# A change to a kernel

A Trainium2 kernel in Tile. Each change is traced through the code before it is run; then its result is given, and at the end why.

## The inputs

From the reference program:

~~~python
D_MODEL = 1024
BATCH = 1
SEQ = 256
DEPTH = 1
ATTN_HEADS = 8
HEAD_DIM = D_MODEL // 16
ATTN_WIDTH = ATTN_HEADS * HEAD_DIM
ROPE_DIM = HEAD_DIM // 4
ROPE_THETA = 500000.0
MOBA_BLOCK = 256
MOBA_TOP_K = 3
QUERY_CHUNK = 64
POOL_WINDOWS = (2, 4, 8, 16)
POOL_GROUPS = len(POOL_WINDOWS)
POOL_WIDTH = D_MODEL // 2
POOL_GROUP_DIM = POOL_WIDTH // POOL_GROUPS
N_BRANCHES = 2
IN_WIDTH = 3 * ATTN_WIDTH + POOL_WIDTH + N_BRANCHES * D_MODEL
D_FF = 2816
CONV_WIDTH = 3
EPS = 1e-6
NEG_INF = -1e30
kernel_name = "hybrid_moba_pool_convffn"
_drawn_inputs = setup_inputs
def setup_inputs(seed: int = 0) -> dict:
    key = jax.random.key(seed)
    ks = jax.random.split(key, 17)
    L = DEPTH
    f32 = jnp.float32
    def nrm(k, shape, scale):
        return jax.random.normal(k, shape, f32) * scale
    return {
        "x": nrm(ks[0], (BATCH, SEQ, D_MODEL), 1.0),
        "norm_mix_g": 1.0 + nrm(ks[1], (L, D_MODEL), 0.02),
        "w_in": nrm(ks[2], (L, D_MODEL, IN_WIDTH), D_MODEL ** -0.5),
        "b_gate": nrm(ks[3], (L, N_BRANCHES * D_MODEL), 0.1),
        "q_norm_g": 1.0 + nrm(ks[4], (L, HEAD_DIM), 0.02),
        "k_norm_g": 1.0 + nrm(ks[5], (L, HEAD_DIM), 0.02),
        "w_pool": nrm(ks[6], (L, POOL_GROUPS, POOL_GROUP_DIM, POOL_GROUP_DIM), POOL_GROUP_DIM ** -0.5),
        "pool_scale": 1.0 + nrm(ks[7], (L, POOL_WIDTH), 0.1),
        "w_branch_attn": nrm(ks[8], (L, ATTN_WIDTH, D_MODEL), ATTN_WIDTH ** -0.5),
        "w_branch_pool": nrm(ks[9], (L, POOL_WIDTH, D_MODEL), POOL_WIDTH ** -0.5),
        "w_out": nrm(ks[10], (L, D_MODEL, D_MODEL), D_MODEL ** -0.5),
        "norm_ffn_g": 1.0 + nrm(ks[11], (L, D_MODEL), 0.02),
        "w_up": nrm(ks[12], (L, D_MODEL, 2 * D_FF), D_MODEL ** -0.5),
        "conv_w": nrm(ks[13], (L, CONV_WIDTH, 2 * D_FF), CONV_WIDTH ** -0.5),
        "conv_b": nrm(ks[14], (L, 2 * D_FF), 0.02),
        "w_down": nrm(ks[15], (L, D_FF, D_MODEL), D_FF ** -0.5),
    }
def setup_inputs(seed=0):
    import zlib
    import numpy as np
    out = dict(_drawn_inputs(seed))
    spreads = {}
    factors = {'norm_mix_g': 4.839,
     'b_gate': 3.091,
     'q_norm_g': 8.0,
     'k_norm_g': 8.0,
     'norm_ffn_g': 4.003,
     'conv_b': 4.211}
    for name, (base, spread) in spreads.items():
        noise = np.random.default_rng([zlib.crc32(name.encode()), seed]).standard_normal(out[name].shape)
        drawn = base * np.exp(spread * noise) if base else spread * noise
        out[name] = __import__('jax').numpy.asarray(drawn.astype(out[name].dtype))
    for name, factor in factors.items():
        out[name] = (out[name] * factor).astype(out[name].dtype)
    return out
~~~

## The kernel

This version passes the check below. Lines that stand in the diff are not repeated here, as marked.

~~~python
from contextlib import ExitStack
import concourse.bass as bass
import concourse.tile as tile
from concourse import mybir
from concourse.masks import make_identity
from concourse._compat import with_exitstack
F32 = mybir.dt.float32
F32R = mybir.dt.float32r
AF = mybir.ActivationFunctionType
ALU = mybir.AluOpType
AX = mybir.AxisListType
P = 128
S = 256
NT = S // P
D = 1024
KD = D // P
H = 8
DH = 64
AW = H * DH
KA = AW // P
PW = 512
NG = 4
WINDOWS = (2, 4, 8, 16)
FF = 2816
KF = FF // P
ROPE = 16
HALF = ROPE // 2
EPS = 1e-6
NEG = -1e30
CH = 2048
C_FFN = 0
C_BG = C_FFN + KD
C_PS = C_BG + 2 * KD
C_CW = C_PS + NG
C_CB = C_CW + 3 * 2 * KF
C_QG = C_CB + 2 * KF
C_KG = C_QG + DH
C_COS = C_KG + DH
# ... lines 39 to 44 stand in the diff
    nc = tc.nc
    const = ctx.enter_context(tc.tile_pool(name="const", bufs=1))
    raw_p = ctx.enter_context(tc.tile_pool(name="raw", bufs=4))
    whi_p = ctx.enter_context(tc.tile_pool(name="whi", bufs=4))
    wlo_p = ctx.enter_context(tc.tile_pool(name="wlo", bufs=4))
# ... lines 50 to 93 stand in the diff
    nc.gpsimd.memset(mask, 0.0)
    nc.gpsimd.affine_select(out=mask[:, 1:3, :], in_=mask[:, 1:3, :], compare_op=ALU.is_ge, fill=NEG,
                            base=0, pattern=[[0, 2], [-1, P]], channel_multiplier=1)
# ... lines 97 to 158 stand in the diff
        ss = tmp.tile([P, H], F32, tag="ss", name=f"ss_{name}{t}")
        nc.vector.tensor_reduce(ss, q2, axis=AX.X, op=ALU.add)
# ... lines 161 to 177 stand in the diff
        flat = qg.rearrange("p h d -> p (h d)")
# ... lines 179 to 196 stand in the diff
        for k in range(KD):
            sl = slice(k * 256 + c * P, k * 256 + (c + 1) * P)
            mm3(ps[:, 0:S], (hi[:, sl], lo[:, sl]), (xhi[:, k, :], xlo[:, k, :]), k == 0, k == KD - 1)
        return ps
    poolh = act.tile([P, NG, S], F32R, tag="poolh", name="poolh")
    pooll = act.tile([P, NG, S], F32R, tag="pooll", name="pooll")
    PAD = 16
    def pool_group(g, ps):
        w = WINDOWS[g]
        u = tmp.tile([P, PAD + S], F32, tag="pu", name=f"pu{g}")
        nc.gpsimd.memset(u[:, 0:PAD], 0.0)
        nc.vector.tensor_tensor(u[:, PAD:], ps[:, 0:S], R1, ALU.mult)
        cur, step = u, 1
        while step < w:
            nxt = tmp.tile([P, PAD + S], F32, tag=f"pw{step % 3}", bufs=2, name=f"pw{g}_{step}")
# ... lines 212 to 240 stand in the diff
            rows = slice(j * DH, (j + 1) * DH)
            nc.tensor.matmul(ps[:, j, 0:S], qT[rows, hp, P:S], kT[rows, hp, :], start=True, stop=True)
            nc.tensor.matmul(ps[:, j, S:S + P], qT[rows, hp, 0:P], kT[rows, hp, 0:P], start=True, stop=True)
        sm = tmp.tile([P, 2, 3 * P], F32, tag="sm", name=f"sm{hp}")
        nc.vector.tensor_tensor(sm, ps[:, :, 0:3 * P],
                                mask.rearrange("p a b -> p (a b)")[:, None, :].to_broadcast([P, 2, 3 * P]), ALU.add)
        mx = tmp.tile([P, 2, 2], F32, tag="mx", name=f"mx{hp}")
        nc.vector.tensor_reduce(mx[:, 1, :], sm[:, :, 0:S], axis=AX.X, op=ALU.max)
        nc.vector.tensor_reduce(mx[:, 0, :], sm[:, :, S:3 * P], axis=AX.X, op=ALU.max)
        nc.vector.tensor_scalar(mx, mx, -(DH ** -0.5), None, op0=ALU.mult)
# ... lines 251 to 269 stand in the diff
            h = 2 * hp + j
            cs = slice(h * DH, (h + 1) * DH)
            nc.tensor.matmul(pov[:, 0, j, :], pT[:, j, S:3 * P], vn[:, 0, cs], start=True, stop=True)
            nc.tensor.matmul(pov[:, 1, j, :], pT[:, j, 0:P], vn[:, 0, cs], start=True, stop=False)
# ... lines 274 to 309 stand in the diff
        for k in range(4):
# ... lines 311 to 406 stand in the diff
def _layout(np, x, norm_mix_g, w_in, b_gate, q_norm_g, k_norm_g, w_pool, pool_scale, w_branch_attn,
            w_branch_pool, w_out, norm_ffn_g, w_up, conv_w, conv_b, w_down):
    def cols(v):
        return v.reshape(-1, P).T
    def every(v):
        return np.broadcast_to(v.reshape(1, -1), (P, v.size))
    w_in = w_in[0]
    wqkv = _tiles(np, w_in[:, :3 * AW], 512).reshape(3, P, 2, CH).transpose(0, 2, 1, 3).reshape(6, P, CH)
    wpg = _tiles(np, w_in[:, 3 * AW:], 256).reshape(-1, P, CH)
    up = w_up[0].reshape(D, 2, KF, P).transpose(0, 2, 1, 3).reshape(D, 2 * FF)
    f = np.float32
    inv = np.power(f(500000.0), -(np.arange(HALF, dtype=f) / f(HALF))).astype(f)
    ang = np.arange(S, dtype=f)[:, None] * inv[None, :]
    cos, sin = np.cos(ang).astype(f), np.sin(ang).astype(f)
    cc = np.concatenate([cos, cos], 1).reshape(NT, P, ROPE).transpose(1, 0, 2).reshape(P, -1)
    ss = np.concatenate([-sin, sin], 1).reshape(NT, P, ROPE).transpose(1, 0, 2).reshape(P, -1)
    par = np.concatenate([cols(norm_ffn_g[0]), cols(b_gate[0]), cols(pool_scale[0]),
                          cols(conv_w[0]), cols(conv_b[0]),
                          every(q_norm_g[0]), every(k_norm_g[0]), cc, ss], axis=1)
    return {
        "xT": x[0].T.reshape(KD, P, S).transpose(1, 0, 2),
        "gmix": cols(norm_mix_g[0]),
        "par": par,
        "wqkv": wqkv,
        "wpg": wpg,
        "wpool": w_pool[0].transpose(1, 0, 2).reshape(P, NG * P),
        "wba": _tiles(np, w_branch_attn[0], 512).reshape(2, P, CH),
        "wbp": _tiles(np, w_branch_pool[0], 512).reshape(2, P, CH),
        "wout": _tiles(np, w_out[0], 256).reshape(4, P, CH),
        "wup": _tiles(np, up, 256).reshape(KF, P, CH),
        "wdn": w_down[0].reshape(KF // 2, 2, P, D).transpose(0, 2, 1, 3).reshape(KF // 2, P, CH),
    }
def kernel(**inputs):
    import numpy as np
    import concourse.bacc as bacc
    from concourse.bass_utils import run_bass_kernel_spmd
    nc = bacc.Bacc("TRN2", target_bir_lowering=False, num_devices=1)
    arrays, args = {}, []
    for name, a in _layout(np, **{k: np.asarray(v) for k, v in inputs.items()}).items():
        a = np.ascontiguousarray(a)
        arrays[f"in_{name}"] = a
        args.append(nc.dram_tensor(f"in_{name}", a.shape, mybir.dt.from_np(a.dtype), kind="ExternalInput").ap())
    args.append(nc.dram_tensor("out_T", (P, KD, S), F32, kind="ExternalOutput").ap())
    with tile.TileContext(nc) as tc:
        hybrid_layer_kernel(tc, *args)
    r = run_bass_kernel_spmd(nc, [arrays], core_ids=[0])
    got = r.results[0]["out_T"]
    return np.ascontiguousarray(got.transpose(2, 1, 0).reshape(1, S, D))
~~~

## The check

Each version is built for the chip and then run in the instruction-level simulator with its race detector on. The run must end, and the outputs must be finite and agree with the reference within bounds. A version can fail by a data race, a semaphore race, a deadlock, NaN or inf, wrong values, a read of memory that it has not written, or a refusal by the build. The simulator fills memory that was never written with NaN and refuses most reads of bytes that still belong to an earlier tile. Tile gives a tile its slot at its first write; tiles of one tag take their slots in the order in which the code first writes them, while other ready work may be reordered; a deadlock over slots is found when the kernel is built.

## Change 1, to the kernel above

~~~diff
--- before.py
+++ after.py
@@ -39,6 +39,7 @@
 C_SIN = C_COS + NT * ROPE
 C_END = C_SIN + NT * ROPE
 LAG = 3
+WARM = 12
 @with_exitstack
 def hybrid_layer_kernel(ctx: ExitStack, tc: tile.TileContext, xT_d, gmix_d, par_d, wqkv_d, wpg_d,
                         wpool_d, wba_d, wbp_d, wout_d, wup_d, wdn_d, out_d):
@@ -50,44 +51,100 @@
     act = ctx.enter_context(tc.tile_pool(name="act", bufs=1))
     mm = ctx.enter_context(tc.tile_pool(name="mm", bufs=4, space=bass.MemoryType.PSUM))
     ps2 = ctx.enter_context(tc.tile_pool(name="ps2", bufs=2, space=bass.MemoryType.PSUM))
+    mixer = ExitStack()
+    tmp = mixer.enter_context(tc.tile_pool(name="tmp", bufs=2))
     def bank(name):
         return mm.tile([P, 512], F32, tag="mm", name=name)
-    def split(hi, lo, src, scale=None):
+    def high(hi, src, scale=1.0):
+        nc.scalar.activation(hi, src, AF.Copy, scale=scale)
+    def low(lo, hi, src, scale=None):
         if scale is None:
-            nc.scalar.activation(hi, src, AF.Copy)
             nc.vector.tensor_tensor(lo, src, hi.bitcast(F32), ALU.subtract)
         else:
-            nc.scalar.activation(hi, src, AF.Copy, scale=scale)
             nc.vector.scalar_tensor_tensor(lo, src, scale, hi.bitcast(F32), ALU.mult, ALU.subtract)
-    def weights(src, name, parts=1, shape=None, n=CH):
-        raw = raw_p.tile([P, CH], F32, tag="raw", name=f"raw_{name}")
-        hi = whi_p.tile([P, CH], F32R, tag="whi", name=f"hi_{name}")
-        lo = wlo_p.tile([P, CH], F32R, tag="wlo", name=f"lo_{name}")
-        step = n // parts
-        for i in range(parts):
-            sl = slice(i * step, (i + 1) * step)
-            nc.sync.dma_start(out=raw[:, sl], in_=src[:, sl])
-        for i in range(parts):
-            sl = slice(i * step, (i + 1) * step)
-            split(hi[:, sl], lo[:, sl], raw[:, sl])
-        return hi, lo
     def mm3(out, st, mv, start, stop, **kw):
         (sh, sl), (mh, ml) = st, mv
         nc.tensor.matmul(out, sh, mh, start=start, stop=False, **kw)
         nc.tensor.matmul(out, sh, ml, start=False, stop=False, **kw)
         nc.tensor.matmul(out, sl, mh, start=False, stop=stop, **kw)
-    mixer = ExitStack()
-    tmp = mixer.enter_context(tc.tile_pool(name="tmp", bufs=2))
+    order = [("q", wqkv_d[c]) for c in range(2)] + [("k", wqkv_d[2 + c]) for c in range(2)]
+    order += [("v", wqkv_d[4 + c]) for c in range(2)] + [("p", wpg_d[c]) for c in range(2)]
+    order += [("g", wpg_d[2 + c]) for c in range(KD)] + [("pool", wpool_d)]
+    order += [("bp", wbp_d[c]) for c in range(2)] + [("ba", wba_d[c]) for c in range(2)]
+    order += [("o", wout_d[c]) for c in range(4)]
+    for i in range(KF):
+        order.append(("up", wup_d[i]))
+        if i >= LAG and (i - LAG) % 2 == 0:
+            order.append(("dn", wdn_d[(i - LAG) // 2]))
+    order += [("dn", wdn_d[c]) for c in range((KF - LAG + 1) // 2, KF // 2)]
+    raws, his, los = {}, {}, {}
+    loaded = [0]
+    def load(parts=1, between=None):
+        c = loaded[0]
+        if c == len(order):
+            return
+        loaded[0] += 1
+        name, src = order[c]
+        n = src.shape[-1]
+        raws[c] = raw_p.tile([P, CH], F32, tag="raw", name=f"raw_{name}{c}")
+        cuts = [i * n // parts for i in range(parts + 1)] if isinstance(parts, int) else parts
+        for i in range(len(cuts) - 1):
+            if between:
+                between(i)
+            nc.sync.dma_start(out=raws[c][:, cuts[i]:cuts[i + 1]], in_=src[:, cuts[i]:cuts[i + 1]])
+    pieces = []
+    for c, (name, src) in enumerate(order):
+        n, parts = src.shape[-1], 4 if name == "q" else 2 if src.shape[-1] == CH else 1
+        pieces += [(c, slice(i * n // parts, (i + 1) * n // parts), i == 0, i == parts - 1) for i in range(parts)]
+    at = [0, 0]
+    def next_high():
+        if at[0] < len(pieces):
+            c, sl, first, _ = pieces[at[0]]
+            at[0] += 1
+            if first:
+                his[c] = whi_p.tile([P, CH], F32R, tag="whi", name=f"hi_{order[c][0]}{c}")
+                los[c] = wlo_p.tile([P, CH], F32R, tag="wlo", name=f"lo_{order[c][0]}{c}")
+            high(his[c][:, sl], raws[c][:, sl])
+    def next_low():
+        if at[1] < at[0]:
+            c, sl, _, last = pieces[at[1]]
+            at[1] += 1
+            low(los[c][:, sl], his[c][:, sl], raws[c][:, sl])
+            if last:
+                load()
+    def ahead():
+        next_high()
+        next_low()
+    used = [0]
+    def chunk(name):
+        c = used[0]
+        used[0] += 1
+        assert order[c][0] == name and all(p[0] > c for p in pieces[at[1]:]), (name, order[c][0])
+        return his[c], los[c]
+    ones = const.tile([P, P], F32, name="ones")
+    nc.vector.memset(ones, 1.0)
     gmix = const.tile([P, KD], F32, name="gmix")
     nc.scalar.dma_start(out=gmix, in_=gmix_d)
     xT = act.tile([P, KD, S], F32, name="xT")
     xhi = act.tile([P, KD, S], F32R, tag="xhi", name="xhi")
     xlo = act.tile([P, KD, S], F32R, tag="xlo", name="xlo")
     par = const.tile([P, C_END], F32, name="par")
+    scrap = const.tile([P, 1], F32, name="scrap")
+    nc.scalar.activation(scrap, ones[:, 0:1], AF.Copy)
+    XC = ([0, 512, 1024, 2048], [0, 1024, 2048])
+    for c in range(2):
+        def with_x(i):
+            sl = slice(4 * c + XC[c][i] // 512, 4 * c + XC[c][i + 1] // 512)
+            nc.sync.dma_start(out=xT[:, sl, :], in_=xT_d[:, sl, :])
+        load(XC[c], with_x)
+    nc.scalar.dma_start(out=par, in_=par_d)
+    load(2)
+    load()
+    warm = bank("ps_warm")
+    for i in range(WARM):
+        nc.tensor.matmul(warm[:, 0:P], ones, ones, start=True, stop=True)
     ident = const.tile([P, P], F32, name="ident")
     make_identity(nc, ident)
-    ones = const.tile([P, P], F32, name="ones")
-    nc.gpsimd.memset(ones, 1.0)
     mhalf = const.tile([P, H], F32, name="mhalf")
     nc.gpsimd.memset(mhalf, -0.5)
     mask = const.tile([P, 3, P], F32, name="mask")
@@ -97,62 +154,53 @@
     rcnt = const.tile([P, 16], F32, name="rcnt")
     nc.gpsimd.iota(rcnt, pattern=[[1, 16]], base=1, channel_multiplier=0,
                    allow_small_or_imprecise_dtypes=True)
+    ssum = tmp.tile([P, S], F32, tag="ssum", bufs=1, name="ssum")
+    for k in range(KD):
+        high(xhi[:, k, :], xT[:, k, :], gmix[:, k:k + 1])
+        low(xlo[:, k, :], xhi[:, k, :], xT[:, k, :], gmix[:, k:k + 1])
+        ahead()
+        if k == 0:
+            nc.gpsimd.tensor_tensor(ssum, xT[:, 0, :], xT[:, 0, :], ALU.mult)
+        else:
+            s1 = tmp.tile([P, S], F32, tag="pl", name=f"s1_{k}")
+            nc.gpsimd.tensor_tensor(s1, xT[:, k, :], xT[:, k, :], ALU.mult)
+            nc.gpsimd.tensor_tensor(ssum, ssum, s1, ALU.add)
     nc.vector.reciprocal(rcnt, rcnt)
-    raws = []
-    for c in range(2):
-        raw = raw_p.tile([P, CH], F32, tag="raw", name=f"raw_q{c}")
-        raws.append(raw)
-        for h in range(2):
-            k = 4 * c + 2 * h
-            nc.sync.dma_start(out=xT[:, k:k + 2, :], in_=xT_d[:, k:k + 2, :])
-            nc.sync.dma_start(out=raw[:, h * 1024:(h + 1) * 1024], in_=wqkv_d[c, :, h * 1024:(h + 1) * 1024])
-    nc.scalar.dma_start(out=par, in_=par_d)
-    wq = []
-    for c in range(2):
-        hi = whi_p.tile([P, CH], F32R, tag="whi", name=f"hi_q{c}")
-        lo = wlo_p.tile([P, CH], F32R, tag="wlo", name=f"lo_q{c}")
-        for h in range(4):
-            k = 4 * c + h
-            split(xhi[:, k, :], xlo[:, k, :], xT[:, k, :], gmix[:, k:k + 1])
-            sl = slice(h * 512, (h + 1) * 512)
-            split(hi[:, sl], lo[:, sl], raws[c][:, sl])
-        wq.append((hi, lo))
-    sq = act.tile([P, 2 * KD, S], F32, tag="gates", name="sq")
-    nc.scalar.activation(sq[:, 0:KD], xT, AF.Square)
-    for n in (4, 2, 1):
-        nc.gpsimd.tensor_tensor(sq[:, 0:n], sq[:, 0:n], sq[:, n:2 * n], ALU.add)
     R1 = const.tile([P, S], F32, name="R1")
-    rtok = const.tile([P, NT], F32, name="rtok")
-    def statistics(ss, rtok, R, name):
-        pr = bank(f"ps_{name}")
+    rtok1 = const.tile([P, NT], F32, name="rtok1")
+    R2 = const.tile([P, S], F32, name="R2")
+    rtok2 = const.tile([P, NT], F32, name="rtok2")
+    diag = const.tile([P, NT, P], F32, name="diag")
+    def token_rms(pr, ss, rtok, name):
         for t in range(NT):
             nc.tensor.matmul(pr[:, t:t + 1], ss[:, t * P:(t + 1) * P], ones[:, 0:1], start=True, stop=True)
         v = const.tile([P, NT], F32, name=f"var_{name}")
         nc.vector.tensor_scalar(v, pr[:, 0:NT], 1.0 / D, EPS, op0=ALU.mult, op1=ALU.add)
         nc.gpsimd.tensor_tensor(rtok, v, mhalf[:, 0:NT], ALU.pow)
-        diag = const.tile([P, NT, P], F32, name=f"diag_{name}")
         for t in range(NT):
             nc.vector.tensor_scalar(diag[:, t, :], ident, rtok[:, t:t + 1], None, op0=ALU.mult)
-        pb = bank(f"ps_{name}b")
-        nc.tensor.matmul(pb[:, 0:S], ones, diag.rearrange("p t c -> p (t c)"), start=True, stop=True)
-        nc.vector.tensor_copy(R, pb[:, 0:S])
+    def spread_rms(pb, R):
+        nc.tensor.matmul(pb, ones, diag.rearrange("p t c -> p (t c)"), start=True, stop=True)
+        nc.vector.tensor_copy(R, pb)
     qkT = act.tile([P, 2, KA, S], F32, tag="qk", name="qkT")
     qT, kT = qkT[:, 0], qkT[:, 1]
     vn = act.tile([P, 2 * NT, AW], F32, tag="v", name="vn")
-    def project(w, name):
+    def project(name, hook):
         pt = [bank(f"ps_{name}{t}") for t in range(NT)]
         for k in range(KD):
-            hi, lo = w[k // 4]
+            if k % 4 == 0:
+                hi, lo = chunk(name)
             sl = slice((k % 4) * 512, (k % 4 + 1) * 512)
             for t in range(NT):
                 ts = slice(t * P, (t + 1) * P)
                 mm3(pt[t], (xhi[:, k, ts], xlo[:, k, ts]), (hi[:, sl], lo[:, sl]), k == 0, k == KD - 1)
+            hook(k)
         return pt
-    def norm_rope(pt, t, gcol, dst, name):
-        r = rtok[:, t:t + 1]
+    def norm_evacuate(pt, t, gcol, name):
+        r = rtok1[:, t:t + 1]
         g = par[:, None, gcol:gcol + DH].to_broadcast([P, H, DH])
         p3 = pt.rearrange("p (h d) -> p h d", d=DH)
-        qg = tmp.tile([P, H, DH], F32, tag="qg", name=f"qg_{name}{t}")
+        qg = tmp.tile([P, H, DH], F32, tag="qg", bufs=4, name=f"qg_{name}{t}")
         q2 = tmp.tile([P, H, DH], F32, tag="q2", bufs=1, name=f"q2_{name}{t}")
         nc.scalar.activation(q2, p3, AF.Square, scale=r)
         nc.vector.scalar_tensor_tensor(qg, p3, r, g, ALU.mult, ALU.mult)
@@ -161,17 +209,17 @@
         nc.vector.tensor_scalar(ss, ss, 1.0 / DH, EPS, op0=ALU.mult, op1=ALU.add)
         rh = tmp.tile([P, H], F32, tag="rh", name=f"rh_{name}{t}")
         nc.gpsimd.tensor_tensor(rh, ss, mhalf[:, 0:H], ALU.pow)
-        nc.vector.tensor_tensor(qg, qg, rh[:, :, None].to_broadcast([P, H, DH]), ALU.mult)
+        nc.gpsimd.tensor_tensor(qg, qg, rh[:, :, None].to_broadcast([P, H, DH]), ALU.mult)
         cos = par[:, None, C_COS + t * ROPE:C_COS + (t + 1) * ROPE].to_broadcast([P, H, ROPE])
         sin = par[:, None, C_SIN + t * ROPE:C_SIN + (t + 1) * ROPE]
         ta = tmp.tile([P, H, ROPE], F32, tag="ropea", name=f"ra_{name}{t}")
         tb = tmp.tile([P, H, ROPE], F32, tag="ropeb", name=f"rb_{name}{t}")
-        nc.vector.tensor_tensor(ta, qg[:, :, 0:ROPE], cos, ALU.mult)
-        nc.vector.tensor_tensor(tb[:, :, 0:HALF], qg[:, :, HALF:ROPE],
+        nc.gpsimd.tensor_tensor(ta, qg[:, :, 0:ROPE], cos, ALU.mult)
+        nc.gpsimd.tensor_tensor(tb[:, :, 0:HALF], qg[:, :, HALF:ROPE],
                                 sin[:, :, 0:HALF].to_broadcast([P, H, HALF]), ALU.mult)
-        nc.vector.tensor_tensor(tb[:, :, HALF:ROPE], qg[:, :, 0:HALF],
+        nc.gpsimd.tensor_tensor(tb[:, :, HALF:ROPE], qg[:, :, 0:HALF],
                                 sin[:, :, HALF:ROPE].to_broadcast([P, H, HALF]), ALU.mult)
-        nc.vector.tensor_tensor(qg[:, :, 0:ROPE], ta, tb, ALU.add)
+        nc.gpsimd.tensor_tensor(qg[:, :, 0:ROPE], ta, tb, ALU.add)
         return qg
     def to_heads(qg, t, dst, name):
         pq = bank(f"ps_t{name}{t}")
@@ -179,18 +227,45 @@
         for j in range(KA):
             nc.tensor.transpose(pq[:, j * P:(j + 1) * P], flat[:, j * P:(j + 1) * P], ident)
         nc.scalar.activation(dst[:, :, t * P:(t + 1) * P], pq.rearrange("p (j c) -> p j c", c=P), AF.Copy)
-    ptq = project(wq, "q")
-    statistics(sq[:, 0], rtok, R1, "n1")
-    wk = [weights(wqkv_d[2 + c], f"k{c}", parts=2) for c in range(2)]
-    qg = [norm_rope(ptq[t], t, C_QG, qT, "q") for t in range(NT)]
-    ptk = project(wk, "k")
-    wv = [weights(wqkv_d[4 + c], f"v{c}") for c in range(2)]
+    def on_q(k):
+        if k in (1, 3):
+            next_high()
+            if k == 3:
+                next_low()
+        elif k % 2 == 1:
+            ahead()
+    def on_k(k):
+        if k == 0:
+            stat.append(ps2.tile([P, 2, 512], F32, tag="ps2", name="ps_n1"))
+            token_rms(stat[0][:, 0, :], ssum, rtok1, "n1")
+            for t in range(NT):
+                qg.append(norm_evacuate(ptq[t], t, C_QG, "q"))
+        if k % 2 == 1:
+            ahead()
+        if k == 5:
+            spread_rms(stat[0][:, 1, 0:S], R1)
+    def on_v(k):
+        if k % 2 == 1:
+            ahead()
+        if k == 1:
+            for t in range(NT):
+                kg.append(norm_evacuate(ptk[t], t, C_KG, "k"))
+    qg, kg, stat = [], [], []
+    ptq = project("q", on_q)
+    ptk = project("k", on_k)
+    ptv = project("v", on_v)
+    for t in range(NT):
+        nc.scalar.activation(vn[:, t, :], ptv[t], AF.Copy, scale=rtok1[:, t:t + 1])
     for t in range(NT):
         to_heads(qg[t], t, qT, "q")
-    kg = [norm_rope(ptk[t], t, C_KG, kT, "k") for t in range(NT)]
-    ptv = project(wv, "v")
-    for t in range(NT):
-        nc.scalar.activation(vn[:, t, :], ptv[t], AF.Copy, scale=rtok[:, t:t + 1])
+    due = {}
+    clock = [0]
+    def later(n, fn, *args):
+        due.setdefault(clock[0] + n, []).append((fn, args))
+    def tick():
+        clock[0] += 1
+        for fn, args in due.pop(clock[0], []):
+            fn(*args)
     def feature_tile(w, c, name):
         hi, lo = w
         ps = bank(f"ps_{name}")
@@ -212,29 +287,29 @@
             nc.gpsimd.tensor_copy(nxt[:, 0:step], cur[:, 0:step])
             nc.gpsimd.tensor_tensor(nxt[:, step:], cur[:, step:], cur[:, 0:PAD + S - step], ALU.add)
             cur, step = nxt, 2 * step
+        later(2, pool_mean, g, u, cur)
+    def pool_mean(g, u, cur):
+        w = WINDOWS[g]
         pl = tmp.tile([P, S], F32, tag="pl", name=f"pl{g}")
         nc.vector.scalar_tensor_tensor(pl, cur[:, PAD:], 1.0 / w, u[:, PAD:], ALU.mult, ALU.subtract)
         fix = tmp.tile([P, 16], F32, tag="fix", name=f"fix{g}")
         nc.vector.tensor_tensor(fix[:, 0:w - 1], cur[:, PAD:PAD + w - 1], rcnt[:, 0:w - 1], ALU.mult)
         nc.vector.tensor_tensor(pl[:, 0:w - 1], fix[:, 0:w - 1], u[:, PAD:PAD + w - 1], ALU.subtract)
-        split(poolh[:, g, :], pooll[:, g, :], pl)
+        high(poolh[:, g, :], pl)
+        later(1, low, pooll[:, g, :], poolh[:, g, :], pl)
     for b in range(2):
-        w = weights(wpg_d[b], f"p{b}")
+        w = chunk("p")
         for c in range(2):
-            pool_group(2 * b + c, feature_tile(w, c, f"u{b}{c}"))
+            ps = feature_tile(w, c, f"u{b}{c}")
+            tick()
+            ahead()
+            pool_group(2 * b + c, ps)
         if b == 0:
             for t in range(NT):
                 to_heads(kg[t], t, kT, "k")
-    gates = act.tile([P, 2 * KD, S], F32, tag="gates", name="gates")
-    def gate_block(b):
-        w = weights(wpg_d[2 + b], f"g{b}")
-        for c in range(2):
-            f = 2 * b + c
-            ps = feature_tile(w, c, f"g{b}{c}")
-            nc.vector.tensor_tensor(gates[:, f, :], ps[:, 0:S], R1, ALU.mult)
     ath = act.tile([P, KA, S], F32R, tag="ath", name="ath")
     atl = act.tile([P, KA, S], F32R, tag="atl", name="atl")
-    last_exp = []
+    gates = act.tile([P, 2 * KD, S], F32, name="gates")
     def scores(hp):
         ps = ps2.tile([P, 2, 512], F32, tag="ps2", name=f"ps_s{hp}")
         for j in range(2):
@@ -251,19 +326,20 @@
         sums = tmp.tile([P, 2, 2], F32, tag="sums", name=f"sums{hp}")
         for j in range(2):
             for t, cols in ((1, slice(0, S)), (0, slice(S, 3 * P))):
-                e = nc.scalar.activation(sm[:, j, cols], sm[:, j, cols], AF.Exp, bias=mx[:, t, j:j + 1],
-                                         scale=DH ** -0.5, accum_out=sums[:, t, j:j + 1])
-        last_exp.append(e)
-        rs = tmp.tile([P, 2, 2], F32, tag="rs", name=f"rs{hp}")
-        nc.vector.reciprocal(rs, sums)
-        return sm, rs
-    def values(hp, sm, rs):
+                nc.scalar.activation(sm[:, j, cols], sm[:, j, cols], AF.Exp, bias=mx[:, t, j:j + 1],
+                                     scale=DH ** -0.5, accum_out=sums[:, t, j:j + 1])
+        later(2, weigh, hp, sm, sums)
+    def weigh(hp, sm, sums):
         pp = ps2.tile([P, 2, 512], F32, tag="ps2", name=f"ps_p{hp}")
         for j in range(2):
             for b in range(3):
                 nc.tensor.transpose(pp[:, j, b * P:(b + 1) * P], sm[:, j, b * P:(b + 1) * P], ident)
+        rs = tmp.tile([P, 2, 2], F32, tag="rs", name=f"rs{hp}")
+        nc.vector.reciprocal(rs, sums)
         pT = tmp.tile([P, 2, 3 * P], F32, tag="pT", name=f"pT{hp}")
         nc.scalar.activation(pT, pp[:, :, 0:3 * P], AF.Copy)
+        later(1, values, hp, pT, rs)
+    def values(hp, pT, rs):
         po = bank(f"ps_o{hp}")
         pov = po[:, 0:2 * P].rearrange("p (t j d) -> p t j d", t=2, j=2)
         for j in range(2):
@@ -274,36 +350,41 @@
             nc.tensor.matmul(pov[:, 1, j, :], pT[:, j, P:S], vn[:, 1, cs], start=False, stop=True)
         an = tmp.tile([P, 2, 2, DH], F32, tag="an", name=f"an{hp}")
         nc.vector.tensor_tensor(an, pov, rs[:, :, :, None].to_broadcast([P, 2, 2, DH]), ALU.mult)
-        return an
+        later(1, heads_out, hp, an)
     def heads_out(hp, an):
         pa = bank(f"ps_a{hp}")
         for t in range(NT):
             nc.tensor.transpose(pa[:, t * P:(t + 1) * P], an[:, t].rearrange("p j d -> p (j d)"), ident)
-        split(ath[:, hp, :], atl[:, hp, :], pa[:, 0:S])
-    sc, an = {}, {}
-    for step in range(KA + 2):
-        if step < KA:
-            sc[step] = scores(step)
-        gate_block(step) if step < KD else None
-        if 1 <= step <= KA:
-            an[step - 1] = values(step - 1, *sc[step - 1])
-        if 2 <= step <= KA + 1:
-            heads_out(step - 2, an[step - 2])
-    for b in range(KA + 2, KD):
-        gate_block(b)
-    with tc.issue_after(last_exp[-1].ins):
-        for f in range(2 * KD):
+        high(ath[:, hp, :], pa[:, 0:S])
+        low(atl[:, hp, :], ath[:, hp, :], pa[:, 0:S])
+    def sigmoids(*fs):
+        for f in fs:
             nc.scalar.activation(gates[:, f, :], gates[:, f, :], AF.Sigmoid, bias=par[:, C_BG + f:C_BG + f + 1])
-    wph, wpl = weights(wpool_d, "wpool", n=NG * P)
+    GORDER = list(range(KD // 2, KD)) + list(range(KD // 2))
+    for n in range(2 * KD):
+        if n % 4 == 0:
+            scores(n // 4)
+        b, c = n // 2, n % 2
+        if c == 0:
+            w = chunk("g")
+        ps = feature_tile(w, c, f"g{n}")
+        tick()
+        ahead()
+        nc.vector.tensor_tensor(gates[:, n, :], ps[:, 0:S], R1, ALU.mult)
+        if n == 2 * KD - 2:
+            sigmoids(*range(KD, n + 1))
+    sigmoids(2 * KD - 1)
+    wph, wpl = chunk("pool")
+    pm = [bank(f"ps_m{i}") for i in range(2)]
     for g in range(NG):
-        ps = bank(f"ps_m{g}")
         sl = slice(g * P, (g + 1) * P)
-        mm3(ps[:, 0:S], (wph[:, sl], wpl[:, sl]), (poolh[:, g, :], pooll[:, g, :]), True, True)
-        split(poolh[:, g, :], pooll[:, g, :], ps[:, 0:S], par[:, C_PS + g:C_PS + g + 1])
-    mixer.close()
-    tmp = ctx.enter_context(tc.tile_pool(name="ffn", bufs=2))
-    mh = act.tile([P, KD, S], F32R, tag="qk", name="mh")
-    ml = act.tile([P, KD, S], F32R, tag="v", name="ml")
+        o = pm[g // 2][:, (g % 2) * S:(g % 2 + 1) * S]
+        mm3(o, (wph[:, sl], wpl[:, sl]), (poolh[:, g, :], pooll[:, g, :]), True, True)
+    for g in range(NG):
+        o = pm[g // 2][:, (g % 2) * S:(g % 2 + 1) * S]
+        high(poolh[:, g, :], o, par[:, C_PS + g:C_PS + g + 1])
+        low(pooll[:, g, :], poolh[:, g, :], o, par[:, C_PS + g:C_PS + g + 1])
+    ahead()
     def branch(src, oph, opl, j, w):
         hi, lo = w
         ps = bank(f"ps_b{src}{j}")
@@ -311,96 +392,161 @@
             sl = slice(k * 512 + (j % 4) * P, k * 512 + (j % 4 + 1) * P)
             mm3(ps[:, 0:S], (hi[:, sl], lo[:, sl]), (oph[:, k, :], opl[:, k, :]), k == 0, k == 3)
         return ps
-    for c in range(2):
-        w = weights(wbp_d[c], f"bp{c}")
-        for j in range(4 * c, 4 * c + 4):
-            ps = branch("p", poolh, pooll, j, w)
-            nc.vector.tensor_tensor(gates[:, KD + j, :], ps[:, 0:S], gates[:, KD + j, :], ALU.mult)
-    for c in range(2):
-        w = weights(wba_d[c], f"ba{c}")
-        for j in range(4 * c, 4 * c + 4):
-            ps = branch("a", ath, atl, j, w)
-            nc.vector.tensor_tensor(gates[:, j, :], ps[:, 0:S], gates[:, j, :], ALU.mult)
-            nc.vector.tensor_tensor(gates[:, j, :], gates[:, j, :], gates[:, KD + j, :], ALU.add)
-            split(mh[:, j, :], ml[:, j, :], gates[:, j, :])
+    for j in range(KD):
+        if j % 4 == 0:
+            w = chunk("bp")
+        ps = branch("p", poolh, pooll, j, w)
+        if j % 2 == 1:
+            tick()
+            ahead()
+        sigmoids(j)
+        nc.vector.tensor_tensor(gates[:, KD + j, :], ps[:, 0:S], gates[:, KD + j, :], ALU.mult)
+    mixer.close()
+    tmp = ctx.enter_context(tc.tile_pool(name="ffn", bufs=2))
+    mh = act.tile([P, KD, S], F32R, tag="qk", name="mh")
+    ml = act.tile([P, KD, S], F32R, tag="v", name="ml")
+    pend = []
+    for j in range(KD):
+        if j % 4 == 0:
+            w = chunk("ba")
+        ps = branch("a", ath, atl, j, w)
+        if j % 2 == 1:
+            ahead()
+        nc.vector.tensor_tensor(gates[:, j, :], ps[:, 0:S], gates[:, j, :], ALU.mult)
+        nc.gpsimd.tensor_tensor(gates[:, j, :], gates[:, j, :], gates[:, KD + j, :], ALU.add)
+        high(mh[:, j, :], gates[:, j, :])
+        if j:
+            low(ml[:, j - 1, :], mh[:, j - 1, :], gates[:, j - 1, :])
+    low(ml[:, KD - 1, :], mh[:, KD - 1, :], gates[:, KD - 1, :])
     hhi = act.tile([P, KD, S], F32R, tag="xhi", name="hhi")
     hlo = act.tile([P, KD, S], F32R, tag="xlo", name="hlo")
     ss2 = tmp.tile([P, S], F32, tag="ss2", bufs=1, name="ss2")
-    def paired(w, opers, name):
+    def tile_part(w, opers, c, ps, ks):
         hi, lo = w
         oph, opl = opers
-        ps = [bank(f"ps_{name}{c}") for c in range(2)]
-        for ks in (range(KD - 1), range(KD - 1, KD)):
+        for k in ks:
+            sl = slice(k * 256 + c * P, k * 256 + (c + 1) * P)
+            mm3(ps[:, 0:S], (hi[:, sl], lo[:, sl]), (oph[:, k, :], opl[:, k, :]), k == 0, k == KD - 1)
+    def residual(j, ps):
+        nc.vector.tensor_tensor(xT[:, j, :], ps[:, 0:S], xT[:, j, :], ALU.add)
+        high(hhi[:, j, :], xT[:, j, :], par[:, C_FFN + j:C_FFN + j + 1])
+        s2 = tmp.tile([P, S], F32, tag="s2", name=f"s2_{j}")
+        nc.scalar.activation(s2, xT[:, j, :], AF.Square)
+        if j == 0:
+            nc.gpsimd.tensor_copy(ss2, s2)
+        else:
+            nc.gpsimd.tensor_tensor(ss2, ss2, s2, ALU.add)
+        low(hlo[:, j, :], hhi[:, j, :], xT[:, j, :], par[:, C_FFN + j:C_FFN + j + 1])
+    for b in range(4):
+        w = chunk("o")
+        ps = [bank(f"ps_out{b}{c}") for c in range(2)]
+        if b == 0:
+            for ks in (range(KD - 1), range(KD - 1, KD)):
+                for c in range(2):
+                    tile_part(w, (mh, ml), c, ps[c], ks)
+            ahead()
+            residual(0, ps[0])
+            ahead()
+            residual(1, ps[1])
+        else:
             for c in range(2):
-                for k in ks:
-                    sl = slice(k * 256 + c * P, k * 256 + (c + 1) * P)
-                    mm3(ps[c][:, 0:S], (hi[:, sl], lo[:, sl]), (oph[:, k, :], opl[:, k, :]),
-                        k == 0, k == KD - 1)
-        return ps
-    for b in range(4):
-        w = weights(wout_d[b], f"o{b}")
-        ps = paired(w, (mh, ml), f"o{b}")
-        for c in range(2):
-            j = 2 * b + c
-            nc.vector.tensor_tensor(xT[:, j, :], ps[c][:, 0:S], xT[:, j, :], ALU.add)
-            split(hhi[:, j, :], hlo[:, j, :], xT[:, j, :], par[:, C_FFN + j:C_FFN + j + 1])
-            s2 = tmp.tile([P, S], F32, tag="s2", name=f"s2_{j}")
-            nc.scalar.activation(s2, xT[:, j, :], AF.Square)
-            if j == 0:
-                nc.gpsimd.tensor_copy(ss2, s2)
-            else:
-                nc.gpsimd.tensor_tensor(ss2, ss2, s2, ALU.add)
-    R2 = const.tile([P, S], F32, name="R2")
-    rtok2 = const.tile([P, NT], F32, name="rtok2")
-    acc = [ps2.tile([P, 2, 512], F32, tag="ps2", name=f"ps_d{i}") for i in range(2)]
+                tile_part(w, (mh, ml), c, ps[c], range(KD))
+                ahead()
+                residual(2 * b + c, ps[c])
     acch, accl = {}, {}
-    def conv(ps, f, name):
+    def taps(u, f, c):
+        cw = [par[:, C_CW + j * 2 * KF + f:C_CW + j * 2 * KF + f + 1] for j in range(3)]
+        nc.vector.scalar_tensor_tensor(c[:, 1:S], u[:, 0:S - 1], cw[1], c[:, 1:S], ALU.mult, ALU.add)
+        nc.vector.scalar_tensor_tensor(c[:, 2:S], u[:, 0:S - 2], cw[0], c[:, 2:S], ALU.mult, ALU.add)
+    def normed(ps, f, name):
         u = tmp.tile([P, S], F32, tag="u", bufs=3, name=f"u_{name}")
         nc.vector.tensor_tensor(u, ps[:, 0:S], R2, ALU.mult)
-        cw = [par[:, C_CW + j * 2 * KF + f:C_CW + j * 2 * KF + f + 1] for j in range(3)]
-        cb = par[:, C_CB + f:C_CB + f + 1]
         c = tmp.tile([P, S], F32, tag="cv", bufs=4, name=f"c_{name}")
-        nc.scalar.activation(c, u, AF.Identity, scale=cw[2], bias=cb)
-        nc.vector.scalar_tensor_tensor(c[:, 1:S], u[:, 0:S - 1], cw[1], c[:, 1:S], ALU.mult, ALU.add)
-        nc.vector.scalar_tensor_tensor(c[:, 2:S], u[:, 0:S - 2], cw[0], c[:, 2:S], ALU.mult, ALU.add)
-        return c
-    def up(i):
-        w = weights(wup_d[i], f"up{i}")
-        ps = paired(w, (hhi, hlo), f"up{i}")
-        if i == 0:
-            statistics(ss2, rtok2, R2, "n2")
-        cg = conv(ps[0], i, f"g{i}")
-        cv = conv(ps[1], KF + i, f"v{i}")
-        nc.scalar.activation(cg, cg, AF.Silu)
-        nc.vector.tensor_tensor(cv, cg, cv, ALU.mult)
-        ah = tmp.tile([P, S], F32R, tag="ah", bufs=LAG + 2, name=f"ah{i}")
-        al = tmp.tile([P, S], F32R, tag="al", bufs=LAG + 2, name=f"al{i}")
-        split(ah, al, cv)
-        acch[i], accl[i] = ah, al
+        cw = par[:, C_CW + 2 * 2 * KF + f:C_CW + 2 * 2 * KF + f + 1]
+        nc.scalar.activation(c, u, AF.Identity, scale=cw, bias=par[:, C_CB + f:C_CB + f + 1])
+        return u, c
+    def gate_part(i, ps):
+        return normed(ps, i, f"g{i}")
+    def gate_done(i, uc):
+        taps(uc[0], i, uc[1])
+        nc.scalar.activation(uc[1], uc[1], AF.Silu)
+    def value_done(i, g, uc):
+        taps(uc[0], KF + i, uc[1])
+        nc.vector.tensor_tensor(uc[1], g[1], uc[1], ALU.mult)
+        acch[i] = tmp.tile([P, S], F32R, tag="ah", bufs=LAG + 2, name=f"ah{i}")
+        accl[i] = tmp.tile([P, S], F32R, tag="al", bufs=LAG + 2, name=f"al{i}")
+        high(acch[i], uc[1])
+        return uc[1]
+    acc = []
     wd = {}
-    def down(i):
-        if i % 2 == 0:
-            wd[i // 2] = weights(wdn_d[i // 2], f"dn{i // 2}")
+    def down(i, ms):
+        if i % 2 == 0 and i // 2 not in wd:
+            wd[i // 2] = chunk("dn")
         hi, lo = wd[i // 2]
-        for m in range(KD):
+        for m in ms:
             sl = slice((i % 2) * D + m * P, (i % 2) * D + (m + 1) * P)
-            (sh, s_l), (a, b) = (hi[:, sl], lo[:, sl]), (acch[i], accl[i])
             o = acc[m // 4][:, (m // 2) % 2, (m % 2) * S:(m % 2 + 1) * S]
             first = i == 0 and m % 2 == 0
-            last = i == KF - 1
-            nc.tensor.matmul(o, sh, a, start=first, stop=False, skip_group_check=True)
-            nc.tensor.matmul(o, sh, b, start=False, stop=False, skip_group_check=True)
-            nc.tensor.matmul(o, s_l, a, start=False, stop=last, skip_group_check=True)
-    for i in range(KF + LAG):
-        if i < KF:
-            up(i)
+            nc.tensor.matmul(o, hi[:, sl], acch[i], start=first, stop=False, skip_group_check=True)
+            nc.tensor.matmul(o, hi[:, sl], accl[i], start=False, stop=False, skip_group_check=True)
+            nc.tensor.matmul(o, lo[:, sl], acch[i], start=False, stop=i == KF - 1, skip_group_check=True)
+    def finish(i, act_i):
+        low(accl[i], acch[i], act_i)
+    w0 = chunk("up")
+    ps0 = [bank(f"ps_up0{c}") for c in range(2)]
+    for ks in (range(KD - 1), range(KD - 1, KD)):
+        for c in range(2):
+            tile_part(w0, (hhi, hlo), c, ps0[c], ks)
+    ahead()
+    ahead()
+    stat = ps2.tile([P, 2, 512], F32, tag="ps2", name="ps_n2")
+    token_rms(stat[:, 0, :], ss2, rtok2, "n2")
+    w1 = chunk("up")
+    ps1 = [bank(f"ps_up1{c}") for c in range(2)]
+    tile_part(w1, (hhi, hlo), 0, ps1[0], range(KD))
+    spread_rms(stat[:, 1, 0:S], R2)
+    ug = gate_part(0, ps0[0])
+    uv = normed(ps0[1], KF, "v0")
+    gate_done(0, ug)
+    done = value_done(0, ug, uv)
+    ahead()
+    for i in range(1, KF):
+        if i > 1:
+            w1 = chunk("up")
+            ps1 = [bank(f"ps_up{i}{c}") for c in range(2)]
+            tile_part(w1, (hhi, hlo), 0, ps1[0], range(KD))
+            ahead()
+        finish(i - 1, done)
+        ug = gate_part(i, ps1[0])
+        tile_part(w1, (hhi, hlo), 1, ps1[1], range(KD))
+        ahead()
+        gate_done(i, ug)
+        uv = normed(ps1[1], KF + i, f"v{i}")
         if i >= LAG:
-            down(i - LAG)
+            if i == LAG:
+                acc += [ps2.tile([P, 2, 512], F32, tag="ps2", name=f"ps_d{n}") for n in range(2)]
+            down(i - LAG, range(KD))
+            ahead()
+        done = value_done(i, ug, uv)
+    finish(KF - 1, done)
+    for i in range(KF - LAG, KF - 2):
+        down(i, range(KD))
+        ahead()
+        ahead()
     for b in range(4):
+        for i in (KF - 2, KF - 1):
+            down(i, (2 * b, 2 * b + 1))
         o = tmp.tile([P, 2, S], F32, tag="o", bufs=2, name=f"o{b}")
         nc.vector.tensor_tensor(o, acc[b // 2][:, b % 2, :].rearrange("p (a s) -> p a s", a=2),
                                 xT[:, 2 * b:2 * b + 2, :], ALU.add)
         nc.sync.dma_start(out=out_d[:, 2 * b:2 * b + 2, :], in_=o)
+    last = {}
+    for i in nc.cur_bb.bb.instructions:
+        if i.engine in last:
+            tc.add_manual_dep(i, last[i.engine].name,
+                              mybir.DependencyInfo(mybir.DependencyClass.NoSync, mybir.DependencyReason.DATA),
+                              reason="program order")
+        last[i.engine] = i
 def _tiles(np, w, cols):
     k, n = w.shape
     return w.reshape(k // P, P, n // cols, cols).transpose(2, 1, 0, 3)
~~~

### Trace

1. The hunks, in order.
   - `WARM = 12` is a constant.
   - `tmp` opens earlier. `split` becomes `high` and `low`, and `weights` becomes `order`, `load`, `next_high`, `next_low` and `chunk` over tags raw, whi and wlo.
   - `ones` moves to the vector engine. `scrap`, 12 warm matmuls into an mm bank, and new `xT`/raw load cuts appear.
   - `ssum` (tmp, bufs=1) and `s1` (tag pl) replace `sq`. `diag` becomes one shared const tile. Statistics move to a ps2 tile.
   - `qg` gets `bufs=4`. Rope moves to GpSimd, and hooks drive the projections.
   - `later`/`tick` delay `pool_mean`, `weigh`, `values` and `heads_out`.
   - `gates` loses its tag. Sigmoids are placed by index. `pm` packs two groups per bank.
   - bp, ba, out and the FFN are re-pipelined. NoSync program-order edges close the function.

2. Does `chunk` ever return unconverted weights? Pieces are q 4+4, k 4, v 4, p 4, g 16, pool 1, bp 4, ba 4, o 8, then 2 per up/dn. The eight `ahead()` calls convert pieces 0-7. During q, highs reach 12 and lows 11. The k project takes chunk 2 with piece 11 (chunk 3) next. The v project takes chunk 4 at low 15 (chunk 5). p takes chunk 6 at low 19 (chunk 7), and g takes chunk 8 at low 23 (chunk 9). The assertion holds in each case.

3. Later chunks: g ends at highs 40, lows 39. Pool is chunk 16 (piece 36), and piece 39 belongs to chunk 18. bp 17 is taken at low 40, ba 19 at 44, o 21 at 48 and up0 25 at 56. At i=3 `down(0)` takes chunk 29 at low 64, which is chunk 30. `order` holds 25+22+11=58 chunks. At i=21, dn9 is chunk 56, and dn10 is chunk 57, converted by the same iteration. The assertion never fires.

4. Can a weight slot be wanted before its readers are written? High 12 opens chunk 4 in chunk 0's slot, after q has used it. High 37 opens chunk 17 at n=13, and chunk 13 was read at n=10 and 11. High 69 opens chunk 33 at i=5, and dn0 (29) was last read by `down(1)` at i=4. Every previous reader comes earlier in program order. Raw starts with four loads, and `load()` comes only after the last `low` of a chunk, so chunk c+4 follows chunk c. No cycle.

5. The `xT` cuts: c=0 gives tiles 0:1, 1:2, 2:4; c=1 gives 4:6, 6:8. All eight are loaded before the `high` calls. `ones` is memset before `scrap` and the warm matmuls read it.

6. PSUM: mm has 4 banks and ps2 two tiles of 2 banks, 8 in total. Warm, q0, q1, k0 take four. k1 takes warm's bank. v0 and v1 take q's, evacuated in `on_k(0)`. `pr` and `pb` use separate halves of ps_n1. In `pm`, each group is complete before the next start clears bits, and the Trainium skill (PSUM) says that clearing leaves data intact, so two finished groups in one bank are safe.

7. Delayed pool work: `pool_group` runs at clocks 1, 2, 3, 4, and the means at 3, 4, 5, 6. u2 needs u0, which `pool_mean(0)` reads at clock 3, before `pool_group(2)`. For g3 at clock 4, tag pw1 has g2's `cur` alive until clock 5. Could its step-4 tile deadlock? Even if it needs that slot, GpSimd waits on the vector mean at clock 5, and the vector work in between needs only earlier GpSimd results. pl holds at most two live tiles. Closed.

8. Attention: scores at n=0 is issued at clock 4, weigh at 6, values at 7, heads_out at 8. The last head pair is at clocks 16, 18, 19, 20, and 20 is n=15. Nothing stays in `due` when `mixer.close()` runs. Sigmoids cover 8-14, 15, then 0-7 once each, before their multiplies.

9. GpSimd's new operands (`qg`, `par`, `rh`, `ta`, `tb`, `xT`, `s1`, `ssum`, gates) are all SBUF, so none touches PSUM. `accl[i]` gets its `low` in the next iteration, before `down(i)` three iterations later.

10. Space: the change adds qg slots and `ssum`, so the total is formed in bytes per partition. Weights: 3 tags × 4 × 8192 = 98304. act: xT, xhi, xlo, qk, v at 8192 each = 40960; poolh, pooll, ath, atl at 4096 = 16384; gates 16384; in all 73728. const, rounded to 32: ones 512, gmix 32, par 396×4=1584 (1600), scrap 32, ident 512, mhalf 32, mask 1536, rcnt 64, R1 and R2 2048, rtok1/rtok2 64, diag 1024, two variances 64 = 7520.

11. tmp: ssum 1024, pl 2048, qg 4×2048=8192, q2 2048, ss and rh 128, ropea and ropeb 2048, pu 2176, pw1 and pw2 4352, fix 128, sm 6144, pT 6144, mx, sums, rs 192, an 2048. Sum 36672. The ffn pool replaces tmp later and is smaller.

12. Total: 98304 + 73728 + 7520 + 36672 = 216224 bytes. The Trainium skill (SBUF) gives 224 KiB active less a 16 KiB descriptor scratch, about 208 KiB, which is 212992 bytes. The excess is 3232 bytes.

13. Does the same sum fit the passing version? There qg takes 4096 less, ssum (1024) and scrap (32) are absent, and one more diag (1024) exists: 216224 − 4096 − 1024 − 32 + 1024 = 212096. That lies 896 bytes under the limit, consistent with a pass. The overlap is real: raw, whi, wlo, act and const stay open while tmp is, and no tile of tmp is moved out before `mixer.close()`.

14. Weighing: piece order, slots, delayed closures and banks all close. The program-order loop adds edges that agree with the traced order; how the builder treats them in detail is not shown. The one place that does not close is space, met when pools are placed, before any run, and certain on every schedule if the 16 KiB scratch is reserved. The forecast is that the build will refuse the kernel for lack of SBUF.

Verdict before the run: the build refuses it (chance of passing: 24 in 100).

### Result

The version was refused by the build.

~~~text
ValueError: Not enough space for pool "tmp" with 35.8125 kb per partition, max_allocated=0 in MemoryType.SB. There was 32.5 kb per partition left
  Pool allocated at kernel.py:55
  line 597, in kernel: hybrid_layer_kernel(tc, *args)
~~~

## Trying a fix

Steps 10 to 12 found this: pool "tmp" asks for 35.8125 kb, the 36672 bytes of step 11, against 32.5 kb left, a gap of 3392 bytes. The repair moves the four qg buffers, 8192 bytes, into the `gates` slot, idle until the first gate multiply.

~~~diff
--- before.py
+++ after.py
@@ -186,4 +186,5 @@
     qT, kT = qkT[:, 0], qkT[:, 1]
     vn = act.tile([P, 2 * NT, AW], F32, tag="v", name="vn")
+    qgs = act.tile([P, 4 * NT, H, DH], F32, tag="gates", name="qgs")
     def project(name, hook):
         pt = [bank(f"ps_{name}{t}") for t in range(NT)]
@@ -201,5 +202,5 @@
         g = par[:, None, gcol:gcol + DH].to_broadcast([P, H, DH])
         p3 = pt.rearrange("p (h d) -> p h d", d=DH)
-        qg = tmp.tile([P, H, DH], F32, tag="qg", bufs=4, name=f"qg_{name}{t}")
+        qg = qgs[:, t + (0 if name == "q" else NT)]
         q2 = tmp.tile([P, H, DH], F32, tag="q2", bufs=1, name=f"q2_{name}{t}")
         nc.scalar.activation(q2, p3, AF.Square, scale=r)
@@ -310,5 +311,5 @@
     ath = act.tile([P, KA, S], F32R, tag="ath", name="ath")
     atl = act.tile([P, KA, S], F32R, tag="atl", name="atl")
-    gates = act.tile([P, 2 * KD, S], F32, name="gates")
+    gates = act.tile([P, 2 * KD, S], F32, tag="gates", name="gates")
     def scores(hp):
         ps = ps2.tile([P, 2, 512], F32, tag="ps2", name=f"ps_s{hp}")
~~~

The tmp pool falls to 28480 bytes against 33280 left, and act does not grow, since `qgs` and `gates` both take 16384 bytes in one slot. The last `to_heads` of kg is traced before the first write of `gates`, so no slot cycle arises, and four separate parts of `qgs` keep q and k apart. The remaining risk is a fault that the refusal hid, in the delayed closures or the closing dependency loop. Chance of passing: 77 in 100.

The patched version passed the check.

The run confirms that the 3392 bytes needed came free: the pools fit, and the delayed closures and closing edges passed the same check; the patched version was not run on a chip. The patch cures the fault and keeps all four buffers. It gives up the independence of `gates`, whose first write now waits for the last `to_heads` of k, an order the tensor engine's queue already gave. `ssum` could move likewise, but alone frees too little.

## Why change 1 failed

The rule comes from the message: a pool's whole reservation must fit beside every pool open with it, whatever the schedule. Before the change, `qg` had two buffers, and `sq` used the `gates` slot in `act` instead of a place in `tmp`. Without the two extra `qg` buffers and `ssum`, the pool needs 31552 bytes, which would fit.

On a chip. The build refuses this version, so no program exists and nothing reaches a chip.

The trace in hindsight. The forecast before the run of change 1 was right, by the right cause. Steps 11 to 13 decided it, and the sum in step 11 is exact. Step 12 is false in "The excess is 3232 bytes": the message leaves 160 bytes less than its totals imply, and the printed lines do not explain them. Step 13 is therefore likely off in "896 bytes under the limit": with the same 160 bytes, 736. Step 14's condition "if the 16 KiB scratch is reserved" is supported by the near match. The build refusal did not test the findings on slots, PSUM and delayed closures; the patched version, which keeps those lines, passed the check.

To carry over. When a change raises `bufs` on a tag or moves a buffer out of a shared tag into another pool, add up every pool open at that moment in bytes per partition against the usable SBUF, since here the 5120 bytes added to `tmp` exceeded the 1728 bytes that it would otherwise have had to spare (33280 less 31552).
